# A change to a kernel

A Trainium2 kernel in Tile. Each change is traced through the code before it is run; then its result is given, and at the end why.

## The inputs

From the reference program:

~~~python
D_MODEL = 1024
BATCH = 1
SEQ = 512
DEPTH = 1
D_PLE = 256
M_HEADS = 4
M_QK = 128
M_V = 256
M_WIDTH = M_HEADS * M_V
M_CHUNK = 64
CONV_W = 4
A_HEADS = 8
A_DH = 64
A_WIDTH = A_HEADS * A_DH
IDX_HEADS = 8
IDX_DH = 64
TOPK_MAX = 256
Q_BLOCK = 128
REL_BUCKETS = 32
REL_MAX_DIST = 128
D_MIX = M_WIDTH + A_WIDTH
EPS = 1e-6
PROJ_SIZES = [
    M_HEADS * M_QK,
    M_HEADS * M_QK,
    M_WIDTH,
    M_WIDTH,
    M_WIDTH,
    2 * M_HEADS,
    A_WIDTH,
    A_WIDTH,
    A_WIDTH,
    A_WIDTH,
    IDX_HEADS * IDX_DH,
    IDX_DH,
    IDX_HEADS,
]
PROJ_TOTAL = int(sum(PROJ_SIZES))
SPLIT_POINTS = [int(v) for v in np.cumsum(PROJ_SIZES)[:-1]]
kernel_name = "hybrid_mlstm_dsa_parallel_heads"
_drawn_inputs = setup_inputs
def setup_inputs(seed: int = 0) -> dict:
    key = jax.random.key(seed)
    ks = jax.random.split(key, 16)
    f32 = jnp.float32
    x = jax.random.normal(ks[0], (BATCH, SEQ, D_MODEL), f32)
    p = jax.random.normal(ks[1], (DEPTH, BATCH, SEQ, D_PLE), f32)
    w_in = jax.random.normal(ks[2], (DEPTH, D_MODEL, PROJ_TOTAL), f32) * D_MODEL ** -0.5
    i_bias = 0.1 * jax.random.normal(ks[3], (DEPTH, M_HEADS), f32)
    f_bias = jnp.linspace(3.0, 6.0, M_HEADS, dtype=f32)[None] + 0.1 * jax.random.normal(ks[4], (DEPTH, M_HEADS), f32)
    b_gate = jnp.concatenate([i_bias, f_bias], axis=-1)
    conv_w = jax.random.normal(ks[5], (DEPTH, CONV_W, 2 * M_HEADS * M_QK), f32) * CONV_W ** -0.5
    w_out = jax.random.normal(ks[6], (DEPTH, D_MIX, D_MODEL), f32) * D_MIX ** -0.5
    norm_in = 1.0 + 0.1 * jax.random.normal(ks[7], (DEPTH, D_MODEL), f32)
    m_norm = 1.0 + 0.1 * jax.random.normal(ks[8], (DEPTH, M_WIDTH), f32)
    rel_bias = 0.5 * jax.random.normal(ks[9], (REL_BUCKETS, A_HEADS), f32)
    w_ple = jax.random.normal(ks[10], (DEPTH, D_PLE, D_MODEL), f32) * D_PLE ** -0.5
    w_ple_gate = jax.random.normal(ks[11], (DEPTH, D_MODEL, D_MODEL), f32) * D_MODEL ** -0.5
    norm_final = 1.0 + 0.1 * jax.random.normal(ks[12], (D_MODEL,), f32)
    return {"x": x, "p": p, "w_in": w_in, "b_gate": b_gate, "conv_w": conv_w, "w_out": w_out,
            "norm_in": norm_in, "m_norm": m_norm, "rel_bias": rel_bias, "w_ple": w_ple,
            "w_ple_gate": w_ple_gate, "norm_final": norm_final}
def setup_inputs(seed=0):
    import zlib
    import numpy as np
    out = dict(_drawn_inputs(seed))
    spreads = {}
    factors = {}
    for name, (base, spread) in spreads.items():
        noise = np.random.default_rng([zlib.crc32(name.encode()), seed]).standard_normal(out[name].shape)
        drawn = base * np.exp(spread * noise) if base else spread * noise
        out[name] = __import__('jax').numpy.asarray(drawn.astype(out[name].dtype))
    for name, factor in factors.items():
        out[name] = (out[name] * factor).astype(out[name].dtype)
    return out
~~~

## The kernel

This version passes the check below. Parts that the changes do not touch are left out, as marked.

~~~python
import heapq
import math
from contextlib import ExitStack
from itertools import chain
import numpy as np
import concourse.bass as bass
import concourse.tile as tile
from concourse import mybir
from concourse.masks import make_identity
from concourse._compat import with_exitstack
F32 = mybir.dt.float32
F32R = mybir.dt.float32r
AF = mybir.ActivationFunctionType
OP = mybir.AluOpType
PSUM = bass.MemoryType.PSUM
DRAM = bass.MemoryType.DRAM
P = 128
S = 512
D = 1024
NT = S // P
KT = D // P
MH, MQK, MV = 4, 128, 256
AH, DH = 8, 64
IH, IDH = 8, 64
TOPK = min(256, S // 4)
BUCKETS, MAXDIST = 32, 128
DPLE = 256
EPS = 1e-6
NTMP, NKEEP = 8, 37
COST_SC, COST_CV, COST_TK, COST_MX, RATE_M, RATE_A = 1.7, 2.0, 3.0, 2.0, 4.0, 2.8
NR, NW, ND, NS = 3, 4, 4, 1
QK0 = 10
POOLW = (0, 1, 2)
LAG1, LAG2, SW = 2, 1, 1664
BIG = 1e30
C_MQ, C_MK, C_MV, C_MO, C_MZ = 0, 512, 1024, 2048, 3072
C_IF = 4096
C_AQ, C_AK, C_AV, C_AZ = 4104, 4616, 5128, 5640
C_IQ, C_IK, C_IW = 6152, 6664, 6728
@with_exitstack
def block_kernel(ctx: ExitStack, tc: tile.TileContext, x, p, w_in, b_gate, conv_w, w_out, norm_in,
                 m_norm, rel_bias, w_ple, w_ple_gate, norm_final, buckets, out):
    nc = tc.nc
    V, A, G, T = nc.vector, nc.scalar, nc.gpsimd, nc.tensor
    def pool(name, bufs=1, space=None):
        kw = {} if space is None else {"space": space}
        return ctx.enter_context(tc.tile_pool(name=name, bufs=bufs, **kw))
    cp = pool("const")
    wp = pool("weights")
    sp = pool("slots")
    dp = pool("scratch", space=DRAM)
    pp = pool("psum", space=PSUM)
    def urgent():
        return tc.high_priority(offset=4000)
    def slot(tag, bufs, dtype=F32, shape=(P, S), name=None):
        return sp.tile(list(shape), dtype, tag=tag, bufs=bufs, name=name or tag)
    def tmp(name, dtype=F32, shape=(P, S)):
        return slot("t", NTMP, dtype, shape, name)
    def keep(name, dtype=F32, shape=(P, S)):
        return slot("L", NKEEP, dtype, shape, name)
    def mm_bank(name):
        return pp.tile([P, S], F32, tag="mm", bufs=4, name=name)
    def x_bank(name, shape=(P, S)):
        return pp.tile(list(shape), F32, tag="x", bufs=4, name=name)
    def col(name, n=1, bufs=1):
        return cp.tile([P, n], F32, tag=name, bufs=bufs, name=name)
    def f(ap):
        return ap.bitcast(F32)
# ... lines 69 to 73 left out
    vrows = cp.tile([48, P], F32, name="vrows")
# ... lines 75 to 78 left out
    ident = cp.tile([P, P], F32, name="ident")
# ... lines 80 to 82 left out
    vcols = cp.tile([P, 56], F32, name="vcols")
    def g_in(kt):
        return vcols[:, kt:kt + 1]
    def g_m4(c):
        return vcols[:, 48 + c:49 + c]
    def cw(j, c):
        return vcols[:, 16 + 8 * j + c:17 + 8 * j + c]
    uH = sp.tile([P, KT, S], F32R, tag="uH", bufs=1, name="uH")
    uL = sp.tile([P, KT, S], F32R, tag="uL", bufs=1, name="uL")
    ss = cp.tile([P, NT, 4], F32, name="ss")
    KP = 2
    plan, loaded, ready, count = [], {}, {}, [0, 0, 0]
    def slab(src, k0, nk, cols):
        plan.append(([src[k0 * P:(k0 + nk) * P, c:c + m] for c, m in cols], nk))
    def load(k):
        srcs, nk = plan[k]
        n = sum(src.shape[1] for src in srcs)
        raw = wp.tile([P, KP * S], F32, tag="raw", bufs=NR, name="raw")[:, 0:nk * n].rearrange("p (k n) -> p k n", n=n)
        o = 0
        for src in srcs:
            m = src.shape[1]
            nc.sync.dma_start(raw[:, :, o:o + m], src.rearrange("(k p) c -> p k c", p=P))
            o += m
        loaded[k] = raw
    def split(k):
        raw = loaded.pop(k)
        nk, n = raw.shape[1:]
        h = wp.tile([P, KP * S], F32R, tag="wh", bufs=NW, name="wh")[:, 0:nk * n].rearrange("p (k n) -> p k n", n=n)
        l = wp.tile([P, KP * S], F32R, tag="wl", bufs=NW, name="wl")[:, 0:nk * n].rearrange("p (k n) -> p k n", n=n)
        A.activation(h, raw, AF.Copy)
        V.tensor_tensor(l, raw, f(h), OP.subtract)
        ready[k] = h, l
    def feed(k):
        while count[0] < min(k + ND + 1, len(plan)):
            while count[1] <= count[0] - NR:
                split(count[1])
                count[1] += 1
            load(count[0])
            count[0] += 1
        while count[1] < min(k + NS + 1, len(plan)):
            split(count[1])
            count[1] += 1
    def piece():
        k = count[2]
        feed(k)
        count[2] += 1
        return ready.pop(k)
    back, credit, clock, due = [], [0.0], [0], []
    def later(n, fn, *args):
        heapq.heappush(due, (clock[0] + n, len(order), fn, args))
        order.append(None)
    order = []
    def tick():
        clock[0] += 1
        while due and due[0][0] <= clock[0]:
            _, _, fn, args = heapq.heappop(due)
            fn(*args)
        credit[0] += 1.0
        while back and credit[0] >= 0.0:
            g = back[0]
            cost = next(g, None)
            if cost is None:
                back.remove(g)
            else:
                credit[0] -= cost
        if not back:
            credit[0] = 0.0
    def pair(b):
        return [(C_AQ + P * b, P), (C_AK + P * b, P)]
    for cols in ([(C_IQ, S)], [(C_MQ, S)], [(C_MK, S)], [(C_MV, S)], [(C_MV + S, S)], [(C_MO, S)], [(C_MZ, S)],
                 [(C_MO + S, S)], [(C_MZ + S, S)], [(C_AV, S)], pair(0), pair(1), pair(2), [(C_AZ, S)], pair(3)):
        nk = KP * S // sum(m for _, m in cols)
        for k0 in range(0, KT, nk):
            slab(w_in[0], k0, nk, cols)
    for c in range(2):
        for k0 in range(0, 12, KP):
            slab(w_out[0], k0, KP, [(c * S, S)])
    for c in range(2):
        slab(w_ple[0], 0, 2, [(c * S, S)])
        for k0 in range(0, KT, KP):
            slab(w_ple_gate[0], k0, KP, [(c * S, S)])
    def dense_fm(nb, evac, tok0=0, name="fm"):
        nt = S - tok0
        banks = [mm_bank(f"{name}{b}") for b in range(nb)]
        k0 = 0
        while k0 < KT:
            h, l = piece()
            nk = h.shape[1]
            for b in range(nb):
                bs = slice(b * P, (b + 1) * P)
                for k in range(nk):
                    kt = k0 + k
                    T.matmul(banks[b][:, 0:nt], h[:, k, bs], uH[:, kt, tok0:], start=(kt == 0), stop=False)
                    T.matmul(banks[b][:, 0:nt], h[:, k, bs], uL[:, kt, tok0:], start=False, stop=False)
                    T.matmul(banks[b][:, 0:nt], l[:, k, bs], uH[:, kt, tok0:], start=False, stop=(kt == KT - 1))
                    if kt == KT - 1:
                        evac(b, banks[b])
                    tick()
                    yield
            k0 += nk
    def dense_tm(aH, aL, kts, evac, name="tm"):
        banks = [mm_bank(f"{name}{i}") for i in range(NT)]
        for k0 in range(0, len(kts), KP):
            sub = kts[k0:k0 + KP]
            h, l = piece()
            for i in range(NT):
                for k, kt in enumerate(sub):
                    first = k0 + k == 0
                    last = k0 + k == len(kts) - 1
                    T.matmul(banks[i], aH(kt, i), h[:, k, :], start=first, stop=False)
                    T.matmul(banks[i], aH(kt, i), l[:, k, :], start=False, stop=False)
                    T.matmul(banks[i], aL(kt, i), h[:, k, :], start=False, stop=last)
                    if last:
                        evac(i, banks[i])
                    tick()
                    yield
    def run(*gens):
        for g in gens:
            for _ in g:
                pass
    def weave(main, fill, rate):
        due = 0.0
        for k, _ in enumerate(main):
            due += rate(k)
            while due >= 1.0:
                due -= 1.0
                next(fill, None)
        run(fill)
    def u_h(kt, i):
        return uH[:, kt, i * P:(i + 1) * P]
    def u_l(kt, i):
        return uL[:, kt, i * P:(i + 1) * P]
    gb = cp.tile([P, 2], F32, name="gb")
# ... lines 216 to 218 left out
    NM = 108
    wv = w_in[0].rearrange("(k p) c -> p k c", p=P)
    qi, iqp, iqw, xt = {}, {}, {}, {}
    def evac_iq(b, ps):
        n = S - P
        for s in range(2):
            h = 2 * b + s
            t = qi[h] = keep(f"qi{h}", F32R, (P, n))
            me, other = slice(64 * s, 64 * s + 64), slice(64 - 64 * s, 128 - 64 * s)
            with urgent():
                A.activation(t[me, :], ps[me, 0:n], AF.Copy, scale=IDH ** -0.5)
                V.scalar_tensor_tensor(t[other, :], ps[me, 0:n], IDH ** -0.5, f(t[me, :]),
                                       op0=OP.mult, op1=OP.subtract)
    def iq_step(b, kt):
        h, l = iqw[kt // KP]
        k, bs, n = kt % KP, slice(b * P, (b + 1) * P), S - P
        if b not in iqp:
            iqp[b] = mm_bank(f"iq{b}")
        T.matmul(iqp[b][:, 0:n], h[:, k, bs], uH[:, kt, P:], start=(kt == 0), stop=False)
        T.matmul(iqp[b][:, 0:n], l[:, k, bs], uH[:, kt, P:], start=False, stop=False)
        T.matmul(iqp[b][:, 0:n], h[:, k, bs], uL[:, kt, P:], start=False, stop=(kt == KT - 1))
    def misc_step(kt):
        T.matmul(mps[0:NM, :], mh[:, kt, :], uH[:, kt, :], start=(kt == 0), stop=False)
        T.matmul(mps[0:NM, :], ml[:, kt, :], uH[:, kt, :], start=False, stop=False)
        T.matmul(mps[0:NM, :], mh[:, kt, :], uL[:, kt, :], start=False, stop=(kt == KT - 1))
    def turn(kt, i):
        T.transpose(xt[kt][:, i * P:(i + 1) * P], xs[i][kt // 4][:, (kt % 4) * P:(kt % 4 + 1) * P], ident)
    def spread(i):
        T.transpose(rps[:, i * P:(i + 1) * P], ss[:, i, 3:4].to_broadcast([P, P]), ident)
    def weights(kt):
        q, k = kt // KP, kt % KP
        if k == 0:
            iqw[q] = [wp.tile([P, KP, S], F32R, tag=t, bufs=NW, name=t) for t in ("wh", "wl")]
        h, l = iqw[q]
        A.activation(h[:, k, :], loaded[q][:, k, :], AF.Copy)
        (G if kt in POOLW else V).tensor_tensor(l[:, k, :], loaded[q][:, k, :], f(h)[:, k, :], OP.subtract)
    us = {}
    def scaled(kt):
        us[kt] = tmp("u")
        V.scalar_tensor_tensor(us[kt], xt[kt], g_in(kt), rB, op0=OP.mult, op1=OP.mult)
    def high(kt):
        A.activation(uH[:, kt, :], us[kt], AF.Copy)
    def low(kt):
        V.tensor_tensor(uL[:, kt, :], us.pop(kt), f(uH[:, kt, :]), OP.subtract)
    load(0)
    load(1)
    EN = mybir.EngineType
    with tc.manual_schedule(engines={EN.PE, EN.DVE, EN.Activation, EN.Pool}):
        for kt in range(4):
# ... lines 268 to 298 left out
        for kt in range(KT):
# ... lines 300 to 308 left out
            if kt == 0:
                mraw = wp.tile([P, KT, 80], F32, tag="raw", bufs=NR, name="mraw")
# ... lines 311 to 316 left out
            if kt == 3:
                mh = wp.tile([P, KT, NM], F32R, tag="wh", bufs=NW, name="mh")
                ml = wp.tile([P, KT, NM], F32R, tag="wl", bufs=NW, name="ml")
                G.memset(f(mh)[:, :, 76:104], 0.0)
                G.memset(f(ml)[:, :, 76:104], 0.0)
                for a, b, n in ((0, 0, 76), (104, 76, 4)):
                    A.activation(mh[:, :, a:a + n], mraw[:, :, b:b + n], AF.Copy)
                    G.tensor_tensor(ml[:, :, a:a + n], mraw[:, :, b:b + n], f(mh)[:, :, a:a + n], OP.subtract)
            for b in range(min(kt + 1, 4)):
                for k in range(kt if b < kt or kt >= 4 else 0, kt + 1):
                    iq_step(b, k)
            if kt == 2:
# ... lines 329 to 335 left out
            if kt == 6:
                for q in range(4):
                    loaded.pop(q)
                count[:] = [4, 4, 4]
                feed(3)
        misc_step(6)
        misc_step(7)
    ctx.enter_context(tc.manual_schedule(engines={EN.PE, EN.DVE, EN.Activation, EN.Pool}))
    for b in range(4):
        evac_iq(b, iqp[b])
    k1 = keep("ik1", F32R)
    k2 = keep("ik2", F32R)
    rw = [keep(f"rows{r}") for r in range(4)]
    with urgent():
        for o in (0, 64):
            A.activation(k1[o:o + 64, :], mps[0:64, :], AF.Copy)
            V.tensor_tensor(k2[o:o + 64, :], mps[0:64, :], f(k1[0:64, :]), OP.subtract)
        A.activation(rw[0][64:76, :], mps[64:76, :], AF.Identity, bias=gb[64:76, 0:1], scale=gb[64:76, 1:2])
        A.activation(rw[0][96:108, :], mps[96:108, :], AF.Identity, bias=gb[96:108, 0:1])
    iwt = cp.tile([P, NT, 12], F32, name="iwt")
    rb = cp.tile([BUCKETS, AH], F32, name="rb")
    nc.sync.dma_start(rb, rel_bias)
    oh = tmp("oh", shape=(BUCKETS, S))
    nc.sync.dma_start(oh, buckets)
    tv = sp.tile([P, SW], F32, tag="sH", bufs=1, name="tv")[0:AH, 0:S]
    V.memset(tv[:, 256:S], BIG)
    tdram = dp.tile([AH, P, S], F32, name="tdram")
    def prepare():
        yield 4.0
        iw_ps = x_bank("iw_ps")
        for i in range(1, NT):
            T.transpose(iw_ps[:, i * 12:(i + 1) * 12], rw[0][64:76, i * P:(i + 1) * P], ident[64:76, 64:76])
        yield 1.0
        V.tensor_copy(iwt[:, 1:, :], iw_ps[:, 12:48].rearrange("p (i c) -> p i c", c=12))
        tv_ps = x_bank("tv_ps")
        T.matmul(tv_ps[0:AH, :], rb, oh, start=True, stop=True)
        yield 2.0
        V.tensor_copy(tv[:, 0:256], tv_ps[0:AH, 0:256])
        yield 2.0
        nc.scalar.dma_start(tdram[:, :, 0:384],
                            tv[:, 0:384].rearrange("h (o c) -> h o c", o=1).to_broadcast([AH, P, 384]))
    def load_bias():
        t = sp.tile([P, AH, 2 * P], F32, tag="tz", bufs=1, name="tz")
        nc.scalar.dma_start(t, bass.AP(tensor=tdram.tensor, offset=tdram.offset + P - 1,
                                     ap=[[S - 1, P], [P * S, AH], [1, 2 * P]]))
        return t
    mqk = {}
    def conv(c, raw):
        y = mqk[c]
        for j in range(1, 4):
            V.scalar_tensor_tensor(y[:, j:], raw[:, 0:S - j], cw(3 - j, c), y[:, j:], op0=OP.mult, op1=OP.add)
            yield COST_CV
        A.activation(raw, y, AF.Tanh, scale=0.5)
        yield COST_CV
        V.scalar_tensor_tensor(y, raw, 1.0, y, op0=OP.add, op1=OP.mult)
        yield 1.0
    def evac_qk(c0):
        def go(b, ps):
            c = c0 + b
            y = mqk[c] = keep(f"mqk{c}")
            raw = keep(f"raw{c}")
            A.activation(raw, ps, AF.Copy)
            A.activation(y, ps, AF.Copy, scale=cw(3, c))
            back.insert(len(back) - 1, conv(c, raw))
        return go
# ... lines 401 to 404 left out
    OFF = [0, 512, 896, 1152]
    adram = dp.tile([MH, 1280], F32, name="adram")
    def sequences():
        A.activation(fr[1], fr[0], AF.Abs)
        A.activation(fr[2], fr[1], AF.Exp, scale=-1.0)
        yield 3.0
        A.activation(fr[1], fr[2], AF.Ln, bias=1.0)
        yield 3.0
        V.scalar_tensor_tensor(lr[2], fr[0], 0.0, fr[1], op0=OP.min, op1=OP.subtract)
        yield 1.0
        V.tensor_tensor_scan(lr[1], lr[2], lr[0], 0.0, op0=OP.add, op1=OP.max)
        yield 2.0
        arow = sp.tile([P, SW], F32, tag="sL", bufs=1, name="arow")
# ... lines 418 to 429 left out
        def summed(sc, r, i, h):
            w = iwt[:, i, h:h + 1]
            if h == 0:
                V.tensor_scalar(sc, r, w, None, op0=OP.mult)
            else:
                V.scalar_tensor_tensor(sc, r, w, sc, op0=OP.mult, op1=OP.add)
        def causal(sc, i):
            G.affine_select(out=sc[:, i * P:], in_=sc[:, i * P:], compare_op=OP.is_ge, fill=-1e38, base=0,
                            pattern=[[-1, P]], channel_multiplier=1)
# ... lines 439 to 451 left out
    def topk():
        for r in range(TOPK // 8):
            for i in range(1, NT):
                m8 = col(f"m8_{i}", 8, bufs=2)
                V.max(out=m8, in_=sel[i])
                V.match_replace(out=sel[i], in_to_replace=m8, in_values=sel[i], imm_value=-3e38)
                yield COST_TK
        for i in range(1, NT):
            V.tensor_scalar(sel[i], sel[i], -2e38, BIG, op0=OP.is_gt, op1=OP.mult)
            yield 1.0
        ended[0] = True
    back += [prepare(), scores(), sequences(), topk()]
    run(dense_fm(4, evac_qk(0), name="mq"), dense_fm(4, evac_qk(4), name="mk"))
    vH, vL = {}, {}
    def evac_mv(c):
        def go(i, ps):
            for d, dd in ((0, vH), (1, vL)):
                dd[i, c] = keep(f"v{d}_{i}_{c}", F32R, (P, 2, MV + 2))
            src = ps.rearrange("p (h v) -> p h v", h=2)
            G.memset(f(vH[i, c])[:, :, MV:], 1.0)
            G.memset(f(vL[i, c])[:, :, MV:], 0.0)
            A.activation(vH[i, c][:, :, 0:MV], src, AF.Copy)
            later(1, V.tensor_tensor, vL[i, c][:, :, 0:MV], src, f(vH[i, c])[:, :, 0:MV], OP.subtract)
        return go
    for c in range(2):
        run(dense_tm(u_h, u_l, list(range(KT)), evac_mv(c), name="mv"))
    gcol = cp.tile([P, 2, NT, MH], F32, name="gcol")
# ... lines 479 to 495 left out
    def evac_o(b0):
        def ev(b, ps):
            go[b0 + b] = keep(f"go{b0 + b}")
            A.activation(go[b0 + b], ps, AF.Tanh, scale=0.5)
        return ev
    def evac_z(b0):
        def ev(b, ps):
            sz = tmp("sz")
            g = go[b0 + b]
            A.activation(sz, ps, AF.Tanh, scale=0.5)
            later(1, V.scalar_tensor_tensor, sz, sz, 1.0, ps, OP.add, OP.mult)
            later(2, V.scalar_tensor_tensor, g, g, 1.0, sz, OP.add, OP.mult)
        return ev
    def gates_oz(c):
        yield from dense_fm(4, evac_o(4 * c), name="o")
        yield from dense_fm(4, evac_z(4 * c), name="z")
    mixH, mixL = {}, {}
    def split_mix(h):
        for c in (2 * h, 2 * h + 1):
            mixH[c], mixL[c] = keep(f"mixH{c}", F32R), keep(f"mixL{c}", F32R)
            A.activation(mixH[c], go[c], AF.Copy)
            yield COST_MX
            V.tensor_tensor(mixL[c], go[c], f(mixH[c]), OP.subtract)
            yield COST_MX
    qkH, qkL = {}, {}
    def split_qk(h):
        for c in (h, 4 + h):
            y = mqk.pop(c)
            qkH[c], qkL[c] = keep(f"qkH{c}", F32R), keep(f"qkL{c}", F32R)
            A.activation(qkH[c], y, AF.Copy)
            later(2, V.tensor_tensor, qkL[c], y, f(qkH[c]), OP.subtract)
    ex, sHL = {}, {}
    def decays_load(h, j):
        n = S - j * P
        e = ex[h, j] = tmp("e", shape=(P, n))
        nc.scalar.dma_start(e, bass.AP(tensor=adram.tensor, offset=adram.offset + h * 1280 + OFF[j],
                                       ap=[[0, P], [1, n]]))
    def decays(h, j):
        e = ex[h, j]
        G.affine_select(out=e[:, 0:P], in_=e[:, 0:P], compare_op=OP.is_ge, fill=-BIG, base=0,
                        pattern=[[1, P]], channel_multiplier=-1)
        later(2, A.activation, e, e, AF.Exp, gcol[:, 0, j, h:h + 1])
    def state_scores(h, j):
        if j == 0:
            sHL[h] = [sp.tile([P, SW], F32R, tag=t, bufs=1, name=t) for t in ("sH", "sL")]
# ... lines 541 to 544 left out
        ps = x_bank("st_ps", (P, n))
# ... lines 546 to 552 left out
    def numerators(h, i):
        sH, sL = sHL[h]
        c = h // 2
        ps = x_bank("nm_ps", (P, MV + 2))
        for j in range(i + 1):
# ... lines 558 to 560 left out
            T.matmul(ps, aH, bH, start=(j == 0), stop=False)
            T.matmul(ps, aH, bL, start=False, stop=False)
            T.matmul(ps, aL, bH, start=False, stop=(j == i))
        st = col("st", 4, bufs=4)
        hm = tmp("hm", shape=(P, MV))
        def squares():
            A.activation(st[:, 0:1], ps[:, MV:MV + 1], AF.Square, scale=EPS ** 0.5)
            A.activation(hm, ps[:, 0:MV], AF.Square, scale=MV ** -0.5, accum_out=st[:, 1:2])
        def factor():
            V.scalar_tensor_tensor(st[:, 2:3], st[:, 0:1], gcol[:, 1, i, h:h + 1], st[:, 1:2], op0=OP.max, op1=OP.add)
            G.tensor_tensor(st[:, 3:4], st[:, 2:3], neghalf[:, 0:1], OP.pow)
        def turned():
            hp = x_bank("hp_ps", (P, MV))
            for q in range(2):
                T.transpose(hp[:, q * P:(q + 1) * P], hm[:, q * P:(q + 1) * P], ident)
            later(1, gate, hp)
        def gate(hp):
            for q in range(2):
                g = go[2 * h + q][:, i * P:(i + 1) * P]
                V.scalar_tensor_tensor(g, hp[:, q * P:(q + 1) * P], g_m4(2 * h + q), g, op0=OP.mult, op1=OP.mult)
            if i == NT - 1:
                back.insert(0, split_mix(h))
        later(1, squares)
        later(2, factor)
        later(4, A.activation, hm, ps[:, 0:MV], AF.Copy, 0.0, st[:, 3:4])
        later(6, turned)
    def mlstm():
        steps = [(fn, h, k) for h in range(MH) for fn in (state_scores, numerators) for k in range(NT)]
        for k, (fn, h, i) in enumerate(steps):
            fn(h, i)
            for ahead, prep in ((1, decays), (2, decays_load)):
                if k + ahead < len(steps) and steps[k + ahead][0] is state_scores:
                    later(1, prep, *steps[k + ahead][1:])
            if fn is numerators and i == 0 and h < MH - 1:
                later(2, split_qk, h + 1)
            yield
    az = {}
    def evac_az(b, ps):
        sg = tmp("sgz")
        az[b] = keep(f"az{b}")
        A.activation(sg, ps, AF.Tanh, scale=0.5)
        later(1, V.scalar_tensor_tensor, az[b], sg, 1.0, ps, OP.add, OP.mult)
    av = {}
    def evac_av(i, ps):
        t = av[i] = sp.tile([P, AH, 2 * DH], F32R, tag="av", bufs=NT, name=f"av{i}")
        src = ps.rearrange("p (h d) -> p h d", h=AH)
        A.activation(t[:, :, 0:DH], src, AF.Copy)
        later(1, V.tensor_tensor, t[:, :, DH:], src, f(t)[:, :, 0:DH], OP.subtract)
    aq, ak1, ak2 = {}, {}, {}
    def evac_aqk(pair):
        def go(b, ps):
            for s in range(2):
                me, other = slice(64 * s, 64 * s + 64), slice(64 - 64 * s, 128 - 64 * s)
                h = 2 * pair + s
                if b == 0:
                    t = aq[h] = keep(f"aq{h}", F32R)
                    A.activation(t[me, :], ps[me, :], AF.Copy, scale=-DH ** -0.5)
                    later(1, V.scalar_tensor_tensor, t[other, :], ps[me, :], -DH ** -0.5, f(t[me, :]), OP.mult, OP.subtract)
                else:
                    t1, t2 = ak1[h], ak2[h] = keep(f"ak1_{h}", F32R), keep(f"ak2_{h}", F32R)
                    for o in (me, other):
                        A.activation(t1[o, :], ps[me, :], AF.Copy)
                    for o in (me, other):
                        later(2, V.tensor_tensor, t2[o, :], ps[me, :], f(t1[me, :]), OP.subtract)
        return go
    def attention():
        units = [(h, i) for h in range(AH) for i in range(NT)]
        prob, pt, ha = {}, {}, {}
        def masks(h, i):
            n = (i + 1) * P
            t = prob[h, i] = tmp("pr", shape=(P, n))
            if i > 1:
                G.tensor_scalar(t[:, 0:n - 256], sel[i][:, 0:n - 256], tz[:, h, 0:1], None, op0=OP.add)
            if i > 0:
                V.tensor_tensor(t[:, n - 256:], sel[i][:, n - 256:], tz[:, h, :], OP.add)
        def logits(h, i):
            n = (i + 1) * P
            ps = x_bank("lg_ps", (P, n))
            lhs = aq[h][:, i * P:n]
            T.matmul(ps, lhs, ak1[h][:, 0:n], start=True, stop=False)
            T.matmul(ps, lhs, ak2[h][:, 0:n], start=False, stop=True)
            sm = col("sm", 4, bufs=6)
            t = prob[h, i]
            def least():
                V.tensor_tensor_reduce(t, ps, tz[:, h, P:] if i == 0 else t, 1.0, 3e38, OP.add, OP.min, sm[:, 0:1])
            def norm():
                V.reciprocal(sm[:, 2:3], sm[:, 1:2])
                if i % 2 == 0:
                    V.tensor_scalar(t, t, sm[:, 2:3], None, op0=OP.mult)
            later(1, least)
            later(2, lambda: A.activation(t, t, AF.Exp, bias=sm[:, 0:1], scale=-1.0, accum_out=sm[:, 1:2]))
            later(3, norm)
            if i % 2:
                later(4, A.activation, t, t, AF.Copy, 0.0, sm[:, 2:3])
        def turned(t, i):
            return bass.AP(tensor=t.tensor, offset=t.offset + P * i, ap=[list(t.ap[0]), [3 * P, i + 1], [1, P]])
        def flip(h, i):
            if i == 0:
                pt[h] = [sp.tile([P, SW], F32R, tag=n, bufs=1, name=n) for n in ("sH", "sL")]
            tH, tL = pt[h]
            pr = prob.pop((h, i))
            ps = x_bank("pt_ps", (P, i + 1, P))
            for j in range(i + 1):
                T.transpose(ps[:, j, :], pr[:, j * P:(j + 1) * P], ident)
            later(1, A.activation, turned(tH, i), ps, AF.Copy)
            later(2, V.tensor_tensor, turned(tL, i), ps, f(turned(tH, i)), OP.subtract)
        def values(h):
            tH, tL = pt.pop(h)
            op = x_bank("av_ps")
            for j in range(NT):
                w, js = av[j][:, h, :], slice(4 * P * j, 4 * P * j + S - j * P)
                T.matmul(op[:, j * P:], w, tH[:, js], start=(j == 0), stop=False)
                T.matmul(op[:, j * P:], w, tL[:, js], start=False, stop=(j == NT - 1))
            b, s = h // 2, h % 2
            if s == 0:
                ha[b] = keep(f"ha{b}")
            lo = tmp("lo", shape=(DH, S))
            later(1, A.activation, lo, op[DH:, :], AF.Copy)
            later(2, V.tensor_tensor, ha[b][s * DH:(s + 1) * DH, :], op[0:DH, :], lo, OP.add)
        def close(b):
            c = 8 + b
            mixH[c] = keep(f"mixH{c}", F32R)
            mixL[c] = keep(f"mixL{c}", F32R)
            V.scalar_tensor_tensor(az[b], ha.pop(b), 0.5, az[b], op0=OP.mult, op1=OP.mult)
            later(1, A.activation, mixH[c], az[b], AF.Copy)
            later(2, V.tensor_tensor, mixL[c], az[b], f(mixH[c]), OP.subtract)
        n = len(units)
        masks(*units[0])
        for k in range(n + LAG1 + LAG2):
            if k < n:
                logits(*units[k])
            if k + 1 < n:
                later(1, masks, *units[k + 1])
            q = k - LAG1 - LAG2
            if q >= 0 and q % NT == NT - 1:
                values(q // NT)
                if q // NT % 2:
                    later(4 if q // NT > 1 else 26, close, q // NT // 2)
            if 0 <= k - LAG1 < n:
                flip(*units[k - LAG1])
            yield
    def attention_in(b):
        return dense_fm(2, evac_aqk(b), name="aqk")
    hs, xr = {}, {}
    def evac_out(c):
        def ev(i, ps):
            t = hs[i, c] = keep(f"h{i}_{c}")
            V.tensor_tensor(t, ps, xr[c][:, i, :], OP.add)
            if c:
                later(2, turn_h, c, i, mm_bank("hT_ps").rearrange("p (k t) -> p k t", t=P))
        return ev
    def project(c):
        yield from dense_tm(lambda kt, i: mixH[kt][:, i * P:(i + 1) * P], lambda kt, i: mixL[kt][:, i * P:(i + 1) * P],
                            list(range(12)), evac_out(c), name="wo")
    def load_residual(c):
        t = xr[c] = sp.tile([P, NT, S], F32, tag="tz", bufs=1, name=f"xr{c}")
        nc.sync.dma_start(t, x[0, :, c * S:(c + 1) * S].rearrange("(i p) c -> p i c", p=P))
# ... lines 718 to 723 left out
            decays_load(0, 1)
        if k == QK0 + 18:
            decays(0, 0)
    weave(mlstm(), chain(gates_oz(1), dense_tm(u_h, u_l, list(range(KT)), evac_av, name="av"), attention_in(0),
                         attention_in(1)), lambda k: RATE_M)
    while not ended[0]:
        tick()
    out0 = project(0)
    weave(attention(), chain(attention_in(2), dense_fm(4, evac_az, name="az"), attention_in(3),
                             (next(out0) for _ in range(40))), lambda k: RATE_A)
    load_residual(0)
    plt = sp.tile([P, SW], F32, tag="sH", bufs=1, name="plt")
# ... lines 736 to 738 left out
    hH = sp.tile([P, KT, S], F32R, tag="uH", bufs=1, name="hH")
    hL = sp.tile([P, KT, S], F32R, tag="uL", bufs=1, name="hL")
    pH, pL = {}, {}
    def turn_h(c, i, ps):
        for k in range(4):
            T.transpose(ps[:, k, :], hs[i, c][:, k * P:(k + 1) * P], ident)
        dst = (slice(None), slice(4 * c, 4 * c + 4), slice(i * P, (i + 1) * P))
        later(1, A.activation, hH[dst], ps, AF.Copy)
        later(2, V.tensor_tensor, hL[dst], ps, f(hH[dst]), OP.subtract)
    def turns():
        for i in range(NT):
            turn_h(0, i, x_bank("hT_ps", (P, 4, P)))
            yield 4.0
        for k in range(2):
            ps = x_bank(f"ppt{k}")
            for i in range(NT):
                T.transpose(ps[:, i * P:(i + 1) * P], pl[:, i, k * P:(k + 1) * P], ident)
            pH[k], pL[k] = keep(f"pH{k}", F32R), keep(f"pL{k}", F32R)
            later(1, A.activation, pH[k], ps, AF.Copy)
            later(2, V.tensor_tensor, pL[k], ps, f(pH[k]), OP.subtract)
            yield 4.0
    ple = {}
    def ple_product(c):
        h, l = piece()
        for i in range(NT):
            ps = ple[i, c] = x_bank(f"ple{i}_{c}")
            for k in range(2):
                ts = slice(i * P, (i + 1) * P)
                T.matmul(ps, pH[k][:, ts], h[:, k, :], start=(k == 0), stop=False)
                T.matmul(ps, pH[k][:, ts], l[:, k, :], start=False, stop=False)
                T.matmul(ps, pL[k][:, ts], h[:, k, :], start=False, stop=(k == 1))
                tick()
# ... lines 771 to 773 left out
    gf = sp.tile([P, SW], F32, tag="sL", bufs=1, name="gf")
# ... lines 775 to 777 left out
    def gated(i, c, ps, o, n, acc, wait):
        sg = tmp("sgg", shape=(P, n))
        t = hs[i, c][:, o:o + n]
        A.activation(sg, ps[:, o:o + n], AF.Tanh, scale=0.5)
        def add():
            V.scalar_tensor_tensor(sg, sg, 1.0, ple[i, c][:, o:o + n], op0=OP.add, op1=OP.mult)
            V.scalar_tensor_tensor(t, sg, 0.5, t, op0=OP.mult, op1=OP.add)
            if wait:
                later(2, square)
            else:
                square()
        def square():
            A.activation(sg, t, AF.Square, scale=D ** -0.5, accum_out=acc)
# ... lines 791 to 794 left out
    def evac_gate0(i, ps):
        gated(i, 0, ps, 0, S, fs[i][:, 0:1], True)
        later(4, V.tensor_tensor, hs[i, 0], hs[i, 0], gfin[0], OP.mult)
    def evac_gate1(i, parts):
        r = fs[i][:, 3:4]
        for q, ps in enumerate(parts):
            gated(i, 1, ps, q * 256, 256, fs[i][:, 1 + q:2 + q], False)
            if q == 0:
                V.tensor_scalar(r, fs[i][:, 1:2], fs[i][:, 0:1], EPS, op0=OP.add, op1=OP.add)
            yield
        V.tensor_tensor(r, r, fs[i][:, 2:3], OP.add)
        G.tensor_tensor(r, r, neghalf[:, 0:1], OP.pow)
        V.tensor_tensor(hs[i, 1], hs[i, 1], gfin[1], OP.mult)
        for q in range(2):
            cs = slice(q * 256, (q + 1) * 256)
            V.tensor_scalar(hs[i, 1][:, cs], hs[i, 1][:, cs], r, None, op0=OP.mult)
            A.activation(hs[i, 0][:, cs], hs[i, 0][:, cs], AF.Copy, scale=r)
            if i == NT - 1:
                nc.sync.dma_start(out[0, i * P:(i + 1) * P, S + q * 256:S + (q + 1) * 256], hs[i, 1][:, cs])
        if i < NT - 1:
            nc.sync.dma_start(out[0, i * P:(i + 1) * P, S:], hs[i, 1])
        nc.scalar.dma_start(out[0, i * P:(i + 1) * P, 0:S], hs[i, 0])
        yield
    def h_h(kt, i):
        return hH[:, kt, i * P:(i + 1) * P]
    def h_l(kt, i):
        return hL[:, kt, i * P:(i + 1) * P]
    ple_product(0)
    run(dense_tm(h_h, h_l, list(range(KT)), evac_gate0, name="wg"))
    ple_product(1)
    wg = [piece() for k in range(0, KT, KP)]
    for i in range(NT):
        parts = [mm_bank(f"wg{i}_{q}") for q in range(2 if i == NT - 1 else 1)]
        w = S // len(parts)
        done = evac_gate1(i, [parts[0], parts[-1]])
        for q, ps in enumerate(parts):
            cs = slice(q * w, (q + 1) * w)
            for kt in range(KT):
                h, l = wg[kt // KP]
                T.matmul(ps[:, cs], h_h(kt, i), h[:, kt % KP, cs], start=(kt == 0), stop=False)
                T.matmul(ps[:, cs], h_h(kt, i), l[:, kt % KP, cs], start=False, stop=False)
                T.matmul(ps[:, cs], h_l(kt, i), h[:, kt % KP, cs], start=False, stop=(kt == KT - 1))
                tick()
            next(done)
        run(done)
def _bucket_table():
    t = np.zeros((BUCKETS, S), np.float32)
    exact = BUCKETS // 2
    for c in range(256):
        d = 255 - c
        b = d
        if d >= exact:
            v = np.log(np.float32(d) / np.float32(exact)) / np.float32(math.log(MAXDIST / exact))
            b = min(exact + int(np.float32(v) * np.float32(BUCKETS - exact)), BUCKETS - 1)
        t[b, c] = -1.0
    return t
_INS = ["x", "p", "w_in", "b_gate", "conv_w", "w_out", "norm_in", "m_norm", "rel_bias", "w_ple",
        "w_ple_gate", "norm_final"]
def kernel(**inputs):
# ... lines 854 to 856 left out
    arrays, args = {}, []
    named = [(n, np.ascontiguousarray(inputs[n])) for n in _INS] + [("buckets", _bucket_table())]
    for name, a in named:
        arrays[f"in_{name}_dram"] = a
        args.append(nc.dram_tensor(f"in_{name}_dram", a.shape, mybir.dt.from_np(a.dtype), kind="ExternalInput").ap())
    args.append(nc.dram_tensor("out_0_dram", (1, S, D), F32, kind="ExternalOutput").ap())
# ... lines 863 to 867 left out
~~~

## The check

Each version is built for the chip and then run in the instruction-level simulator with its race detector on. The run must end, and the outputs must be finite and agree with the reference within bounds. A version can fail by a data race, a semaphore race, a deadlock, NaN or inf, wrong values, a read of memory that it has not written, or a refusal by the build. The simulator fills memory that was never written with NaN and refuses most reads of bytes that still belong to an earlier tile. Tile gives a tile its slot at its first write; tiles of one tag take their slots in the order in which the code first writes them, while other ready work may be reordered; a deadlock over slots is found when the kernel is built.

## Change 1, to the kernel above

~~~diff
--- before.py
+++ after.py
@@ -26,12 +26,12 @@
 BUCKETS, MAXDIST = 32, 128
 DPLE = 256
 EPS = 1e-6
-NTMP, NKEEP = 8, 37
-COST_SC, COST_CV, COST_TK, COST_MX, RATE_M, RATE_A = 1.7, 2.0, 3.0, 2.0, 4.0, 2.8
-NR, NW, ND, NS = 3, 4, 4, 1
+NTMP, NHM, NKEEP = 7, 3, 37
+COST_SC, COST_CV, COST_TK, COST_MX, RATE_M, RATE_A = 1.7, 2.0, 2.6, 2.0, 3.5, 3.2
+NR, NW, NS = 3, 4, 1
 QK0 = 10
 POOLW = (0, 1, 2)
-LAG1, LAG2, SW = 2, 1, 1664
+SW = 1664
 BIG = 1e30
 C_MQ, C_MK, C_MV, C_MO, C_MZ = 0, 512, 1024, 2048, 3072
 C_IF = 4096
@@ -109,19 +109,23 @@
         nk, n = raw.shape[1:]
         h = wp.tile([P, KP * S], F32R, tag="wh", bufs=NW, name="wh")[:, 0:nk * n].rearrange("p (k n) -> p k n", n=n)
         l = wp.tile([P, KP * S], F32R, tag="wl", bufs=NW, name="wl")[:, 0:nk * n].rearrange("p (k n) -> p k n", n=n)
-        A.activation(h, raw, AF.Copy)
-        V.tensor_tensor(l, raw, f(h), OP.subtract)
         ready[k] = h, l
-    def feed(k):
-        while count[0] < min(k + ND + 1, len(plan)):
-            while count[1] <= count[0] - NR:
-                split(count[1])
-                count[1] += 1
+        halves = [slice(0, nk // 2), slice(nk // 2, nk)]
+        jobs.extend((k, A.activation, (h[:, q, :], raw[:, q, :], AF.Copy)) for q in halves)
+        jobs.extend((k, V.tensor_tensor, (l[:, q, :], raw[:, q, :], f(h)[:, q, :], OP.subtract)) for q in halves)
+    jobs = []
+    def work():
+        k, fn, args = jobs.pop(0)
+        fn(*args)
+        if (not jobs or jobs[0][0] != k) and count[0] < len(plan):
             load(count[0])
             count[0] += 1
+    def feed(k):
         while count[1] < min(k + NS + 1, len(plan)):
             split(count[1])
             count[1] += 1
+        while jobs and jobs[0][0] <= k:
+            work()
     def piece():
         k = count[2]
         feed(k)
@@ -137,6 +141,8 @@
         while due and due[0][0] <= clock[0]:
             _, _, fn, args = heapq.heappop(due)
             fn(*args)
+        if jobs:
+            work()
         credit[0] += 1.0
         while back and credit[0] >= 0.0:
             g = back[0]
@@ -150,7 +156,7 @@
     def pair(b):
         return [(C_AQ + P * b, P), (C_AK + P * b, P)]
     for cols in ([(C_IQ, S)], [(C_MQ, S)], [(C_MK, S)], [(C_MV, S)], [(C_MV + S, S)], [(C_MO, S)], [(C_MZ, S)],
-                 [(C_MO + S, S)], [(C_MZ + S, S)], [(C_AV, S)], pair(0), pair(1), pair(2), [(C_AZ, S)], pair(3)):
+                 [(C_MO + S, S)], [(C_MZ + S, S)], [(C_AV, S)], pair(0), pair(1), pair(2), pair(3), [(C_AZ, S)]):
         nk = KP * S // sum(m for _, m in cols)
         for k0 in range(0, KT, nk):
             slab(w_in[0], k0, nk, cols)
@@ -180,13 +186,15 @@
                     tick()
                     yield
             k0 += nk
-    def dense_tm(aH, aL, kts, evac, name="tm"):
+    def dense_tm(aH, aL, kts, evac, name="tm", late=False):
         banks = [mm_bank(f"{name}{i}") for i in range(NT)]
         for k0 in range(0, len(kts), KP):
             sub = kts[k0:k0 + KP]
             h, l = piece()
-            for i in range(NT):
-                for k, kt in enumerate(sub):
+            for i, k in ((i, k) for i in range(NT) for k in range(KP)) if not late or k0 + KP < len(kts) else (
+                    (i, k) for k in range(KP) for i in range(NT)):
+                if True:
+                    kt = sub[k]
                     first = k0 + k == 0
                     last = k0 + k == len(kts) - 1
                     T.matmul(banks[i], aH(kt, i), h[:, k, :], start=first, stop=False)
@@ -221,14 +229,14 @@
     qi, iqp, iqw, xt = {}, {}, {}, {}
     def evac_iq(b, ps):
         n = S - P
+        half = [slice(0, 64), slice(64, 128)]
         for s in range(2):
-            h = 2 * b + s
-            t = qi[h] = keep(f"qi{h}", F32R, (P, n))
-            me, other = slice(64 * s, 64 * s + 64), slice(64 - 64 * s, 128 - 64 * s)
-            with urgent():
-                A.activation(t[me, :], ps[me, 0:n], AF.Copy, scale=IDH ** -0.5)
-                V.scalar_tensor_tensor(t[other, :], ps[me, 0:n], IDH ** -0.5, f(t[me, :]),
-                                       op0=OP.mult, op1=OP.subtract)
+            t = qi[2 * b + s] = keep(f"qi{2 * b + s}", F32R, (P, n))
+            A.activation(t[half[s], :], ps[half[s], 0:n], AF.Copy, scale=IDH ** -0.5)
+        for s in range(2):
+            t = qi[2 * b + s]
+            V.scalar_tensor_tensor(t[half[1 - s], :], ps[half[s], 0:n], IDH ** -0.5, f(t[half[s], :]),
+                                   op0=OP.mult, op1=OP.subtract)
     def iq_step(b, kt):
         h, l = iqw[kt // KP]
         k, bs, n = kt % KP, slice(b * P, (b + 1) * P), S - P
@@ -322,6 +330,8 @@
                 for a, b, n in ((0, 0, 76), (104, 76, 4)):
                     A.activation(mh[:, :, a:a + n], mraw[:, :, b:b + n], AF.Copy)
                     G.tensor_tensor(ml[:, :, a:a + n], mraw[:, :, b:b + n], f(mh)[:, :, a:a + n], OP.subtract)
+            if kt == 7:
+                feed(5)
             for b in range(min(kt + 1, 4)):
                 for k in range(kt if b < kt or kt >= 4 else 0, kt + 1):
                     iq_step(b, k)
@@ -336,8 +346,9 @@
             if kt == 6:
                 for q in range(4):
                     loaded.pop(q)
-                count[:] = [4, 4, 4]
-                feed(3)
+                for q in range(4, 4 + NR):
+                    load(q)
+                count[:] = [4 + NR, 4, 4]
         misc_step(6)
         misc_step(7)
     ctx.enter_context(tc.manual_schedule(engines={EN.PE, EN.DVE, EN.Activation, EN.Pool}))
@@ -346,12 +357,12 @@
     k1 = keep("ik1", F32R)
     k2 = keep("ik2", F32R)
     rw = [keep(f"rows{r}") for r in range(4)]
-    with urgent():
-        for o in (0, 64):
-            A.activation(k1[o:o + 64, :], mps[0:64, :], AF.Copy)
-            V.tensor_tensor(k2[o:o + 64, :], mps[0:64, :], f(k1[0:64, :]), OP.subtract)
-        A.activation(rw[0][64:76, :], mps[64:76, :], AF.Identity, bias=gb[64:76, 0:1], scale=gb[64:76, 1:2])
-        A.activation(rw[0][96:108, :], mps[96:108, :], AF.Identity, bias=gb[96:108, 0:1])
+    for o in (0, 64):
+        A.activation(k1[o:o + 64, :], mps[0:64, :], AF.Copy)
+    A.activation(rw[0][64:76, :], mps[64:76, :], AF.Identity, bias=gb[64:76, 0:1], scale=gb[64:76, 1:2])
+    A.activation(rw[0][96:108, :], mps[96:108, :], AF.Identity, bias=gb[96:108, 0:1])
+    for o in (0, 64):
+        V.tensor_tensor(k2[o:o + 64, :], mps[0:64, :], f(k1[0:64, :]), OP.subtract)
     iwt = cp.tile([P, NT, 12], F32, name="iwt")
     rb = cp.tile([BUCKETS, AH], F32, name="rb")
     nc.sync.dma_start(rb, rel_bias)
@@ -361,7 +372,7 @@
     V.memset(tv[:, 256:S], BIG)
     tdram = dp.tile([AH, P, S], F32, name="tdram")
     def prepare():
-        yield 4.0
+        yield 10.0
         iw_ps = x_bank("iw_ps")
         for i in range(1, NT):
             T.transpose(iw_ps[:, i * 12:(i + 1) * 12], rw[0][64:76, i * P:(i + 1) * P], ident[64:76, 64:76])
@@ -454,8 +465,9 @@
             for i in range(1, NT):
                 m8 = col(f"m8_{i}", 8, bufs=2)
                 V.max(out=m8, in_=sel[i])
+                yield COST_TK / 2
                 V.match_replace(out=sel[i], in_to_replace=m8, in_values=sel[i], imm_value=-3e38)
-                yield COST_TK
+                yield COST_TK / 2
         for i in range(1, NT):
             V.tensor_scalar(sel[i], sel[i], -2e38, BIG, op0=OP.is_gt, op1=OP.mult)
             yield 1.0
@@ -562,7 +574,7 @@
             T.matmul(ps, aH, bL, start=False, stop=False)
             T.matmul(ps, aL, bH, start=False, stop=(j == i))
         st = col("st", 4, bufs=4)
-        hm = tmp("hm", shape=(P, MV))
+        hm = sp.tile([P, MV], F32, tag="hm", bufs=NHM, name="hm")
         def squares():
             A.activation(st[:, 0:1], ps[:, MV:MV + 1], AF.Square, scale=EPS ** 0.5)
             A.activation(hm, ps[:, 0:MV], AF.Square, scale=MV ** -0.5, accum_out=st[:, 1:2])
@@ -583,7 +595,7 @@
         later(1, squares)
         later(2, factor)
         later(4, A.activation, hm, ps[:, 0:MV], AF.Copy, 0.0, st[:, 3:4])
-        later(6, turned)
+        later(8, turned)
     def mlstm():
         steps = [(fn, h, k) for h in range(MH) for fn in (state_scores, numerators) for k in range(NT)]
         for k, (fn, h, i) in enumerate(steps):
@@ -596,10 +608,9 @@
             yield
     az = {}
     def evac_az(b, ps):
-        sg = tmp("sgz")
         az[b] = keep(f"az{b}")
-        A.activation(sg, ps, AF.Tanh, scale=0.5)
-        later(1, V.scalar_tensor_tensor, az[b], sg, 1.0, ps, OP.add, OP.mult)
+        A.activation(az[b], ps, AF.Tanh, scale=0.5)
+        later(1, V.scalar_tensor_tensor, az[b], az[b], 1.0, ps, OP.add, OP.mult)
     av = {}
     def evac_av(i, ps):
         t = av[i] = sp.tile([P, AH, 2 * DH], F32R, tag="av", bufs=NT, name=f"av{i}")
@@ -609,19 +620,19 @@
     aq, ak1, ak2 = {}, {}, {}
     def evac_aqk(pair):
         def go(b, ps):
+            half = [slice(0, 64), slice(64, 128)]
             for s in range(2):
-                me, other = slice(64 * s, 64 * s + 64), slice(64 - 64 * s, 128 - 64 * s)
-                h = 2 * pair + s
+                h, me, other = 2 * pair + s, half[s], half[1 - s]
                 if b == 0:
                     t = aq[h] = keep(f"aq{h}", F32R)
-                    A.activation(t[me, :], ps[me, :], AF.Copy, scale=-DH ** -0.5)
-                    later(1, V.scalar_tensor_tensor, t[other, :], ps[me, :], -DH ** -0.5, f(t[me, :]), OP.mult, OP.subtract)
+                    later(s, A.activation, t[me, :], ps[me, :], AF.Copy, 0.0, -DH ** -0.5)
+                    later(s + 2, V.scalar_tensor_tensor, t[other, :], ps[me, :], -DH ** -0.5, f(t[me, :]),
+                          OP.mult, OP.subtract)
                 else:
                     t1, t2 = ak1[h], ak2[h] = keep(f"ak1_{h}", F32R), keep(f"ak2_{h}", F32R)
-                    for o in (me, other):
-                        A.activation(t1[o, :], ps[me, :], AF.Copy)
-                    for o in (me, other):
-                        later(2, V.tensor_tensor, t2[o, :], ps[me, :], f(t1[me, :]), OP.subtract)
+                    for q, o in enumerate((me, other)):
+                        later(2 * s + q, A.activation, t1[o, :], ps[me, :], AF.Copy)
+                        later(2 * s + q + 2, V.tensor_tensor, t2[o, :], ps[me, :], f(t1[me, :]), OP.subtract)
         return go
     def attention():
         units = [(h, i) for h in range(AH) for i in range(NT)]
@@ -685,19 +696,24 @@
             later(1, A.activation, mixH[c], az[b], AF.Copy)
             later(2, V.tensor_tensor, mixL[c], az[b], f(mixH[c]), OP.subtract)
         n = len(units)
+        turns_at, values_at = {}, {}
+        for k, (h, i) in enumerate(units):
+            turns_at.setdefault(k + (4 if i == 0 else 3), []).append((h, i))
+        for h in range(AH):
+            values_at[NT * h + 8] = h
         masks(*units[0])
-        for k in range(n + LAG1 + LAG2):
+        for k in range(NT * AH + 5):
             if k < n:
                 logits(*units[k])
             if k + 1 < n:
                 later(1, masks, *units[k + 1])
-            q = k - LAG1 - LAG2
-            if q >= 0 and q % NT == NT - 1:
-                values(q // NT)
-                if q // NT % 2:
-                    later(4 if q // NT > 1 else 26, close, q // NT // 2)
-            if 0 <= k - LAG1 < n:
-                flip(*units[k - LAG1])
+            if k in values_at:
+                h = values_at[k]
+                values(h)
+                if h % 2:
+                    later(4 if h > 3 else 48 if h == 1 else 24, close, h // 2)
+            for h, i in turns_at.get(k, ()):
+                flip(h, i)
             yield
     def attention_in(b):
         return dense_fm(2, evac_aqk(b), name="aqk")
@@ -711,7 +727,7 @@
         return ev
     def project(c):
         yield from dense_tm(lambda kt, i: mixH[kt][:, i * P:(i + 1) * P], lambda kt, i: mixL[kt][:, i * P:(i + 1) * P],
-                            list(range(12)), evac_out(c), name="wo")
+                            list(range(12)), evac_out(c), name="wo", late=c == 0)
     def load_residual(c):
         t = xr[c] = sp.tile([P, NT, S], F32, tag="tz", bufs=1, name=f"xr{c}")
         nc.sync.dma_start(t, x[0, :, c * S:(c + 1) * S].rearrange("(i p) c -> p i c", p=P))
@@ -724,12 +740,12 @@
             decays_load(0, 1)
         if k == QK0 + 18:
             decays(0, 0)
-    weave(mlstm(), chain(gates_oz(1), dense_tm(u_h, u_l, list(range(KT)), evac_av, name="av"), attention_in(0),
-                         attention_in(1)), lambda k: RATE_M)
+    weave(mlstm(), chain(gates_oz(1), dense_tm(u_h, u_l, list(range(KT)), evac_av, name="av"), attention_in(0)),
+          lambda k: RATE_M)
     while not ended[0]:
         tick()
     out0 = project(0)
-    weave(attention(), chain(attention_in(2), dense_fm(4, evac_az, name="az"), attention_in(3),
+    weave(attention(), chain(attention_in(1), attention_in(2), attention_in(3), dense_fm(4, evac_az, name="az"),
                              (next(out0) for _ in range(40))), lambda k: RATE_A)
     load_residual(0)
     plt = sp.tile([P, SW], F32, tag="sH", bufs=1, name="plt")
@@ -822,19 +838,35 @@
     ple_product(0)
     run(dense_tm(h_h, h_l, list(range(KT)), evac_gate0, name="wg"))
     ple_product(1)
-    wg = [piece() for k in range(0, KT, KP)]
-    for i in range(NT):
+    wg = []
+    def gate_step(i, ps, cs, kt):
+        if kt // KP == len(wg):
+            wg.append(piece())
+        h, l = wg[kt // KP]
+        T.matmul(ps[:, cs], h_h(kt, i), h[:, kt % KP, cs], start=(kt == 0), stop=False)
+        T.matmul(ps[:, cs], h_h(kt, i), l[:, kt % KP, cs], start=False, stop=False)
+        T.matmul(ps[:, cs], h_l(kt, i), h[:, kt % KP, cs], start=False, stop=(kt == KT - 1))
+        tick()
+    def finish(done, q):
+        next(done)
+        if q:
+            run(done)
+    two = [mm_bank(f"wg{i}") for i in range(2)]
+    for k0 in range(0, KT, KP):
+        for i in range(2):
+            for k in range(KP):
+                gate_step(i, two[i], slice(0, S), k0 + k)
+    for i in range(2):
+        done = evac_gate1(i, [two[i], two[i]])
+        later(2 + 2 * i, finish, done, 0)
+        later(3 + 2 * i, finish, done, 1)
+    for i in range(2, NT):
         parts = [mm_bank(f"wg{i}_{q}") for q in range(2 if i == NT - 1 else 1)]
         w = S // len(parts)
         done = evac_gate1(i, [parts[0], parts[-1]])
         for q, ps in enumerate(parts):
-            cs = slice(q * w, (q + 1) * w)
             for kt in range(KT):
-                h, l = wg[kt // KP]
-                T.matmul(ps[:, cs], h_h(kt, i), h[:, kt % KP, cs], start=(kt == 0), stop=False)
-                T.matmul(ps[:, cs], h_h(kt, i), l[:, kt % KP, cs], start=False, stop=False)
-                T.matmul(ps[:, cs], h_l(kt, i), h[:, kt % KP, cs], start=False, stop=(kt == KT - 1))
-                tick()
+                gate_step(i, ps, slice(q * w, (q + 1) * w), kt)
             next(done)
         run(done)
 def _bucket_table():
~~~

### Trace

1. The hunks in order:
 - Constants: `NTMP` 8→7, new `NHM`=3, `COST_TK` 2.6, `RATE_M` 3.5, `RATE_A` 3.2; `ND`, `LAG1`, `LAG2` go.
 - `split`/`work`/`feed`/`tick`: splits become four half jobs per slab; tags raw, wh, wl.
 - Plan: pair(3) before `C_AZ`.
 - `dense_tm` gains `late`.
 - `evac_iq`, k1/k2: reordered.
 - kt 6/7: three loads, then `feed(5)`.
 - `prepare` yields 10; `topk` yields twice per step.
 - hm moves to its own tag; `turned` at +8.
 - `evac_az` in place; `evac_aqk` spread by `later`.
 - attention: new turn and value times.
 - weave: attention_in(1) moves into attention, az goes after pair(3).
 - Tail: two gate tiles share each piece.

2. Slab order. The plan now holds pair 0, 1, 2, 3, then AZ, then w_out. Consumption is `attention_in(0)`, then `attention_in(1), attention_in(2), attention_in(3), dense_fm(4, evac_az`, then out0. They agree.

3. Loader counts. `count[:] = [4 + NR, 4, 4]` means slabs 4, 5, 6 are loaded. `feed(5)` splits while `count[1] < 7`, so 4, 5 and 6, and works jobs up to 5. Each finished slab loads one more: 7 and 8. In general, finishing k loads k+3, and `feed(k)` needs k+1 loaded, which finishing k-2 did. At most three raw tiles are outstanding, as NR=3. Halves: nk is 2 or 4, so `nk // 2` covers all rows.

4. Does `feed(5)` at kt 7 lock wh? iqw 0 and 1 have their last reads in kt 3 (b=3 catches up k 0..3); iqw 2 in kt 5. So at kt 7, mh, iqw 3, h4 and h5 fill four slots, and h6 is first written only in a later tick, after iqw 3 and mh are read. `loaded.pop(q)` for q=3 at kt 6 means `weights(7)` was already issued. Lines 300 to 308 are left out, so the place of `high(7)` is not seen. No cycle appears in the printed lines.

5. `late`: the last slab of project(0) runs k outer, i inner. `sub` always has two entries (8 or 12 kts), and evac runs only at k=1, after all of a bank's products.

6. Does attention start before `ak2[0]` is written? attention_in(0) is now last in its weave: 64+32+16=112 fills, and 32·3.5=112. evac b=1 queues offsets 0 to 5, and only one tick follows, so `t2` (offsets 2 to 5) is still pending. Ticks must come from `while not ended[0]: tick()`. Credit grows 1 per tick. Ticks so far: mq and mk 64, mv 64, gates_oz(0) 64 (its loop is left out, but `QK0 + 18` indexes it), weave 112: 304. Printed costs alone: prepare 15, eight convs at 9 = 72, topk 32·3·2.6+3 = 252.6; that is about 340 before scores, sequences and split_mix. So over 30 ticks remain, and every pending write is emitted before `logits(0,0)`.

7. Later pairs. Heads 2 and 3 are first read at step 8, after 25 fill ticks. attention_in(1) ends at 16, its evacuation at 20. Pair 2 is needed at step 16 (51 ticks) and ends by 37; pair 3 at step 24 (76) and ends by 53. Within evac, `t[other]` at s+2 reads `t[me]` from s; `t2` at 2s+q+2 reads t1 written at 2s. Orders hold.

8. mm banks: az's third bank is first written after tick 52, when pair 3's last evac reads are emitted. az evacs fall at 74, 76, 78, 80, with their V op in the same or next tick; out0 starts at 81. Four bufs suffice.

9. close. values(1) is at step 12 (38 ticks), +48 gives 86, after az[0] at about 75. values(3): step 20, 64+24=88. values(5): step 28, 89+4=93. values(7): step 36, 115+4=119, with mixL[11] at 121. out0's 40 steps reach kts 8 and 9 at ticks 113 to 120. kt 11 comes after four kt 10 steps, near 125, so mixH/mixL 11 exist by then. The extra distance before kt 11 is what `late` buys.

10. flip and values. Unit i=0 turns at +4, the others at +3, at least 9 ticks after logits; Exp and norm end by +4. The last flip of head h is step 4h+6, values at 4h+8, six or more ticks later, past the copies at 1 and 2. In that step `values(h)` is emitted before `flip` opens new sH/sL tiles. x banks in the fullest step: lg, av, pt, pt = 4, all drained by tick 2, with three ticks per step.

11. Tag t in attention: at step 3 mod 4, units K-3..K are live, 4 (K+1 has i=0 and is first written a step later); with lo at most 5, under 7. hm in mLSTM: first write at +1, last read at +8, steps 3 and 4 ticks apart; the one two steps back, 7 ticks earlier, is read in the same tick and was queued first. Three slots hold it.

12. RATE_M 3.5 gives some steps only 3 ticks. `decays` at +1 queues Exp at +2 more: tick 3, just before the next `state_scores`. The boundary is met. Gates for heads 2 and 3 finish near tick 66; head 2's numerators start at 70.

13. Tag L (37): at attention tick 48 there are 16 mix, 15 aq/ak, perhaps 3 sel, 1 ha: about 35. Near az: about 32. In the mv phase the prepare delay of 6 ticks keeps a raw tile longer; a count gives 33 to 37, though scores' lines are partly left out, so the margin there is not proved.

14. Tail. `gate_step` fetches a piece lazily at i=0, k first; four wh tiles stay live, and ple_product(1)'s is read already. `finish(done, 0)` advances to the first yield, `finish(done, 1)` to the second and then runs the rest. Delays 2 to 5 fall inside i=2's 8 ticks. Five mm banks over four bufs: the fifth reuses two[0], drained by then. evac_gate0's offsets end within ple_product(1)'s 8 ticks. The hidden part of `gated` is not judged.

15. `evac_az` in place: ACT writes az[b], then V reads az[b] and ps and writes az[b], elementwise at one address; one PSUM input, as the Trainium skill's PSUM page requires for VectorE. `evac_iq` reorders ACT before V; each V op reads the half its ACT op wrote.

16. Weighing: no certain fault found. The riskiest new access is `logits(0,0)` reading ak2[0], closed by `while not ended[0]: tick()` with topk's cost well beyond the ticks run. What is left is a slot cycle in tag L or wh under lines not shown. The forecast is that the version passes, with deadlock the next most likely.

Verdict before the run: it passes the check (chance of passing: 77 in 100).

### Result

The version read memory that it had not written, or went out of bounds.

~~~text
RuntimeError: Attempt to read data for sbuf tensor ak2_0_2830 (id: 410) accessed memory that's potentially conflicting with
  - go3_1458 (line 56, id: 213)
~~~

## Trying a fix

The message says that ak2_0 was read at bytes that may still be those of go3, an earlier tile: `logits(0, 0)` is emitted before `t2` of head 0 is written. Step 6 looked at this place and counted 32 topk rounds. `TOPK` is min(256, 512 // 4) = 128, so `TOPK // 8` gives 16 rounds, costing 16·3·2.6+3 = 127.8. With prepare 15 and convs 72 that is about 215, leaving scores, sequences and split_mix likely inside the 304 ticks. `ended[0]` is then true and the loop adds no tick. The last evac in `attention_in(0)` gets one tick, firing offsets 0 and 1; `later(2 * s + q + 2, V.tensor_tensor` is still queued. Moving attention_in(1) out of that weave exposed it. A repair must get head 0's pending `t2` writes emitted before `logits(0, 0)`, whatever topk costs; emptying the queue in the waiting loop does that. Pairs 1 to 3 have ticks enough.

~~~diff
--- before.py
+++ after.py
@@ -743,5 +743,5 @@
     weave(mlstm(), chain(gates_oz(1), dense_tm(u_h, u_l, list(range(KT)), evac_av, name="av"), attention_in(0)),
           lambda k: RATE_M)
-    while not ended[0]:
+    while not ended[0] or due:
         tick()
     out0 = project(0)
~~~

Both `t2` writes of head 0, and those of head 1, are emitted before `logits(0, 0)`; each tick pops the queue and nothing queued feeds itself, so the loop ends. The last mLSTM turns and gates now finish first too, with their x banks and hm read before attention opens its own. Mix tiles of head 3 may take tag L slots sooner, before pair 1 needs any. A later fault hidden by this one, in attention or the tail, is the main risk. Chance of passing: 80 in 100.

The patched version passed the check.

The run confirms that emptying `due` before attention closes the early read of `ak2[0]`; the round count and the left-out costs behind it were not tested separately, and the patched version was not run on a chip. The patch cures the fault. It also drains the last mLSTM `turned` and `gate` calls, which `logits(0,0)` does not need, so they are emitted before the first attention steps and not among them. All else in change 1 stays.

## Why change 1 failed

The rule comes from the code: `later` issues work only on ticks, so a read emitted before those ticks precedes its write in program order. Before the change, `attention_in(1)` followed `attention_in(0)` in the mLSTM weave, and its 16 ticks covered every pending write of heads 0 and 1. A chip running the failing order would likely multiply by bytes that an earlier tile left, giving wrong logits (not run).

The trace in hindsight. Step 6 reached the right place, asked the right question and closed it with a wrong number: "topk 32·3·2.6+3 = 252.6" takes `TOPK` as 256, while the kernel prints `TOPK = min(256, S // 4)` with `S = 512`. With 127.8 in its place, the sum of about 340 becomes 15 + 72 + 127.8 = 214.8. Adding 9 printed for sequences and 24 for three `split_mix` calls gives about 248, against 304 ticks, of which the 64 of `gates_oz(0)` rest on a loop that is left out; the cost of `scores` and of the left-out lines of `sequences` is in neither sum. That `ended[0]` was already true is therefore inferred from the failure, not counted from the printed lines. So "over 30 ticks remain" had no support, and a loop whose condition may be false at once guarantees no tick. Step 16 rested its pass on the same figure. The patched version makes the wait depend on the queue itself, so no such sum is needed.

To carry over. When a change defers a tile's writes by ticks or moves their producer to the end of a phase, count the ticks guaranteed before the first read. Take loop counts from the kernel's own constants, and count a conditional drain loop as zero unless its condition covers the pending writes or a complete count shows that it must still run.
